# A change to a kernel

A Trainium2 kernel in Tile for eight cores. Each change is traced through the code before it is run; then its result is given, and at the end why.

## The inputs

From the reference program:

~~~python
D_MODEL = 1024
BATCH = 1
SEQ = 512
DEPTH = 2
CTX_LEN = 256
GRID_W = 64
N_EVEN = (DEPTH + 1) // 2
N_ODD = DEPTH // 2
EPS = 1e-6
RET_HEADS = 4
RET_HEAD_DIM = D_MODEL // 8
RET_W = RET_HEADS * RET_HEAD_DIM
RET_CHUNK = 128
ROPE_BASE = 10000.0
ROPE_PAIRS = (RET_HEAD_DIM // 8, 3 * RET_HEAD_DIM // 16, 3 * RET_HEAD_DIM // 16)
CONV_CH = D_MODEL // 2
CONV_K = 31
EVEN_IN = 4 * RET_W + 2 * CONV_CH
EVEN_MIX = RET_W + CONV_CH
POOL_CH = D_MODEL // 2
POOL_WINDOWS = (2, 4, 8, 16)
POOL_GROUPS = len(POOL_WINDOWS)
POOL_GC = POOL_CH // POOL_GROUPS
SG_CH = D_MODEL // 2
SG_GROUPS = 4
SG_GC = SG_CH // SG_GROUPS
SG_CHUNK = 128
ODD_IN = POOL_CH + 2 * SG_CH
ODD_MIX = POOL_CH + SG_CH
D_FF = ((8 * D_MODEL // 3 + 255) // 256) * 256
kernel_name = 'hybrid_retention_conformer_pool_gmlp_prefix_dit'
_first_inputs = setup_float32
_narrow_inputs = setup_float32
~~~

The reference program's inputs, by name, type and shape, before any split over the cores:

~~~text
x: bfloat16 [1, 512, 1024]
c: bfloat16 [1, 1024]
ctx: bfloat16 [1, 256, 1024]
c_ctx: bfloat16 [1024]
ada_w: bfloat16 [2, 1024, 6144]
ada_b: bfloat16 [2, 6144]
norm_w: bfloat16 [2, 2, 1024]
even_w_in: bfloat16 [1, 1024, 3072]
even_w_out: bfloat16 [1, 1024, 1024]
ret_decay_logit: bfloat16 [1, 2, 4]
conv_dw_w: bfloat16 [1, 31, 512]
conv_ln_w: bfloat16 [1, 512]
conv_ln_b: bfloat16 [1, 512]
odd_w_in: bfloat16 [1, 1024, 1536]
odd_w_out: bfloat16 [1, 1024, 1024]
pool_w: bfloat16 [1, 4, 128, 128]
pool_scale: bfloat16 [1, 512]
sg_ln_w: bfloat16 [1, 512]
sg_ln_b: bfloat16 [1, 512]
sg_w: bfloat16 [1, 4, 128, 128]
sg_b: bfloat16 [1, 4, 128]
ffn_w_gate: bfloat16 [2, 1024, 2816]
ffn_w_up: bfloat16 [2, 1024, 2816]
ffn_w_down: bfloat16 [2, 2816, 1024]
final_norm_w: bfloat16 [1024]
~~~

## The kernel

This version passes the check below. Parts that the changes do not touch are left out, as marked.

~~~python
import numpy as np
import ml_dtypes
import concourse.bass as bass
from concourse import mybir
BF = mybir.dt.bfloat16
F32 = mybir.dt.float32
AF = mybir.ActivationFunctionType
OP = mybir.AluOpType
G = [list(range(8))]
ALL = ("core_a", "core_b", "hbm")
EPS = 1e-6
POOL_WINDOWS = (2, 4, 8, 16)
def input_shard_spec():
    return {
        "ffn_w_gate": (None, None, ALL),
        "ffn_w_up": (None, None, ALL),
        "ffn_w_down": (None, ALL, None),
    }
def _rope_tables():
    l, lc = 512, 256
    pairs = (16, 24, 24)
    t = np.arange(l)
    xs = (np.full(l, float(lc)), (t // 64).astype(np.float64), (t % 64).astype(np.float64))
    cs = (np.arange(lc).astype(np.float64), np.zeros(lc), np.zeros(lc))
    def ang(ps):
        out = []
        for p, n in zip(ps, pairs):
            freq = 10000.0 ** (-np.arange(n) / n)
            out.append(p[:, None] * freq[None, :])
        return np.concatenate(out, axis=1)
# ... lines 31 to 35 left out
def _pool_tables():
    L = 512
    A = np.zeros((4, L, L))
# ... lines 39 to 56 left out
def kernel(tc, ins, outs):
    nc = tc.nc
    V, A, GP, PE, SP = nc.vector, nc.scalar, nc.gpsimd, nc.tensor, nc.sync
# ... lines 60 to 74 left out
    ET = mybir.EngineType
# ... lines 76 to 81 left out
    ):
        cur = [P]
        def T(shape, dt, name):
            return cur[0].tile(shape, dt, name=name)
        def TP(shape, dt, name):
            return P.tile(shape, dt, name=name)
        pctr = [0]
        def PS(shape, dt=F32, b=None):
            if b is None:
                b = pctr[0] % 7
                pctr[0] += 1
            return PSP.tile(shape, dt, name="ps", tag=f"ps{b}")
        def bank(b=None):
            return PS([128, 512], b=b)
        def dep(i, on):
            tc.add_manual_dep(i.ins, on.ins.name, mybir.DependencyInfo(mybir.DependencyClass.Sync, mybir.DependencyReason.DATA), reason="dma order")
        bulk = []
        depth = [3]
        gate_on = [None]
        def bload(t, src):
            i = SP.dma_start(out=t, in_=src)
            if len(bulk) >= depth[0]:
                dep(i, bulk[-depth[0]])
            if gate_on[0] is not None:
                dep(i, gate_on[0])
                gate_on[0] = None
            bulk.append(i)
            return i
        def act(out, in_, func, **kw):
            return A.activation(out=out, in_=in_, func=func, **kw)
        def tt(out, a, b, op):
            return V.tensor_tensor(out=out, in0=a, in1=b, op=op)
        def ts(out, a, s1, op0, s2=None, op1=None):
            if op1 is None:
                return V.tensor_scalar(out=out, in0=a, scalar1=s1, scalar2=None, op0=op0)
            return V.tensor_scalar(out=out, in0=a, scalar1=s1, scalar2=s2, op0=op0, op1=op1)
        def stt(out, a, s1, b, op0, op1, **kw):
            return V.scalar_tensor_tensor(out=out, in0=a, scalar=s1, in1=b, op0=op0, op1=op1, **kw)
        LNEXP = "natural_log_exp_and_others"
        epool = tc.sbuf_pool(name="early", bufs=1)
        cur[0] = epool.__enter__()
        big = T([128, 12, 1024], BF, "big")
        hT = T([128, 8, 768], BF, "hT")
        xt = big[:, 0:6, :]
        xn = big[:, 6:12, :]
        cvec = T([16, 128], BF, "cvec")
        vecA = T([34, 128], BF, "vecA")
        vecB = T([26, 128], BF, "vecB")
        idp = TP([128, 2, 128], BF, "idp")
        ident = idp[:, 0, :]
        permt = idp[:, 1, :]
        It = T([128, 896], F32, "It")
        xv = ins["x"][0].rearrange("(i p) d -> p i d", p=128)
        SP.dma_start(out=cvec[0:8, :], in_=ins["c"].rearrange("o (k p) -> (o k) p", p=128))
        SP.dma_start(out=cvec[8:16, :], in_=ins["c_ctx"].rearrange("(k p) -> k p", p=128))
        SP.dma_start(out=idp[:], in_=ident_d[:])
        SP.dma_start(out=xt[:, 0:2, :], in_=xv[:, 0:2, :])
        GP.iota(It[:], pattern=[[1, 896]], base=-384, channel_multiplier=0, allow_small_or_imprecise_dtypes=True)
        A.preload_act_table_set(LNEXP)
        epst = TP([128, 1], F32, "epst")
        onet = TP([128, 1], F32, "onet")
        ones = TP([128, 128], BF, "ones")
        junk = TP([128, 512], BF, "junk")
# ... lines 145 to 148 left out
        wbank = WPS.tile([128, 512], F32, name="wbank")
        def warm(n):
            for _ in range(n):
                PE.matmul(wbank[:], lhsT=ones[:], rhs=junk[:], start=True, stop=True)
        pid = nc.partition_id()
# ... lines 154 to 166 left out
        ada0a = T([128, 8, 256], BF, "ada0a")
        SP.dma_start(out=ada0a[:], in_=adak[0][:, :, bass.ds(pid * 256, 256)])
        SP.dma_start(out=basec[:], in_=base_d[bass.ds(pid, 1)].rearrange("o p f -> (o p) f"))
        bulk.append(SP.dma_start(out=xt[:, 2:4, :], in_=xv[:, 2:4, :]))
        GP.dma_start(out=cw[0:16, 0:64], in_=ins["conv_dw_w"][0][0:16, bass.ds(pid * 64, 64)])
        GP.dma_start(out=cw[0:15, 64:128], in_=ins["conv_dw_w"][0][16:31, bass.ds(pid * 64, 64)])
        GP.dma_start(out=vecB[0:4, :], in_=ins["pool_scale"].rearrange("o (k p) -> (o k) p", p=128))
        GP.dma_start(out=vecB[4:8, :], in_=ins["sg_ln_w"].rearrange("o (k p) -> (o k) p", p=128))
        GP.dma_start(out=vecB[8:12, :], in_=adab[0][bass.ds(pid * 4 + 16, 4), :])
        GP.dma_start(out=vecB[12:18, :], in_=adab[1][bass.ds(pid * 6, 6), :])
        GP.dma_start(out=vecB[18:22, :], in_=ins["conv_ln_w"].rearrange("o (k p) -> (o k) p", p=128))
        GP.dma_start(out=vecB[22:26, :], in_=ins["conv_ln_b"].rearrange("o (k p) -> (o k) p", p=128))
        ewi = ins["even_w_in"][0].rearrange("(k p) n -> p k n", p=128)
        wab = T([128, 8, 128], BF, "wab")
        wk = T([128, 8, 128], BF, "wk")
        wq = T([128, 8, 128], BF, "wq")
        wv = T([128, 8, 128], BF, "wv")
        wgg = T([128, 8, 128], BF, "wgg")
        ktab = T([128, 2, 768], BF, "ktab")
        xo = T([64, 1024], BF, "xo")
        ada0b = T([128, 8, 512], BF, "ada0b")
        ewo = T([128, 8, 1024], BF, "ewo")
        ada1 = T([128, 8, 768], BF, "ada1")
        sgw = T([64, 4, 128], BF, "sgw")
        def loads_1():
            bload(wab[:, :, 0:64], ewi[:, :, bass.ds(pid * 64 + 2048, 64)])
            bload(wab[:, :, 64:128], ewi[:, :, bass.ds(pid * 64 + 2560, 64)])
            bload(wk[:], ewi[:, :, bass.ds(hd * 128 + 512, 128)])
# ... lines 195 to 208 left out
            bload(sgw[:], ins["sg_w"][0].rearrange("g q p -> q g p")[bass.ds(sh * 64, 64), :, :])
        def load_ffn(i, part=None, prev=None):
            al = TP if i == 0 else T
            if part in (None, 0):
                wg_ = al([128, 8, 352], BF, f"fwg{i}")
                wu_ = al([128, 8, 352], BF, f"fwu{i}")
                wd_ = al([128, 3, 1024], BF, f"fwd{i}")
            else:
                wg_, wu_, wd_ = prev
            for hf in range(2):
                for w_, nm in ((wg_, "ffn_w_gate"), (wu_, "ffn_w_up")):
                    if part in (None, hf):
                        bload(w_[:, 4 * hf:4 * hf + 4], ins[nm][i].rearrange("(k p) n -> p k n", p=128)[:, 4 * hf:4 * hf + 4])
            if part in (None, 1):
                bload(wd_[:, 0:2, :], ins["ffn_w_down"][i][0:256, :].rearrange("(k p) n -> p k n", p=128))
                bload(wd_[0:96, 2, :], ins["ffn_w_down"][i][256:352, :])
            return wg_, wu_, wd_
        def sigm(t, w):
            act(t, t, AF.Exp, scale=-1.0)
            act(t, t, AF.Ln, bias=w)
            act(t, t, AF.Exp, scale=-1.0)
# ... lines 230 to 234 left out
        V.tensor_copy(out=cs[:], in_=cps[:])
# ... lines 236 to 239 left out
        V.reciprocal(out=ce[:], in_=ce[:])
# ... lines 241 to 245 left out
        vA = TP([128, 34], F32, "vA")
# ... lines 247 to 250 left out
        def sq_act(i):
            act(sqj[:], xt[:, i, :], AF.Square, accum_out=ssq[:, i:i + 1])
        def sq_dve(i):
            stt(sqv[:], xt[:, i, :], 1.0, xt[:, i, :], OP.mult, OP.mult, accum_out=ssq[:, i:i + 1])
        def rst_of(i):
            act(rst[:, i:i + 2], ssq[:, i:i + 2], AF.Ln, scale=1.0 / 1024, bias=epst[:])
            act(rst[:, i:i + 2], rst[:, i:i + 2], AF.Exp, scale=-0.5)
        def xnorm(i):
            ts(xn[:, i, :], xt[:, i, :], rst[:, i:i + 1], OP.mult)
# ... lines 260 to 269 left out
        V.tensor_copy(out=lgt[:], in_=lgb16[:])
# ... lines 271 to 283 left out
        V.tensor_copy(out=vA[:], in_=vAp[:])
# ... lines 285 to 294 left out
        ffn0 = load_ffn(0, 0)
        with tc.collective(replica_groups=G, shared_outs=[modA[:]], sems=1) as cc:
            inc = cc.remote_dma_broadcast_einops(modA[:], modAs[:], remote_sem=cc.sems[0], repeat="R p j v -> S p R j v")
            cc.wait_inc(cc.sems[0], inc, acquire=[modA[:]])
        tpb = [PS([128, 2, 512], BF, b=3 + j) for j in range(4)]
        def xT(k, i):
            PE.transpose(tpb[k // 2][:, k % 2, 128 * i:128 * i + 128], xn[:, i, 128 * k:128 * k + 128], ident)
# ... lines 302 to 308 left out
        GP.tensor_tensor(out=Dc[:], in0=c1[:], in1=c2[:], op=OP.add)
# ... lines 310 to 314 left out
        V.tensor_copy(out=cwT[:], in_=cwps[:])
        cdg = T([128, 16, 64], BF, "cdg")
        GP.tensor_tensor(out=cdg[:], in0=i2[:].unsqueeze(1).to_broadcast([128, 16, 64]), in1=cwT[:].unsqueeze(2).to_broadcast([128, 16, 64]), op=OP.mult)
# ... lines 318 to 340 left out
        def hqv(k):
            return hq[:, k, :, bass.ds(sh, 1), :].rearrange("p S o i -> p S (o i)")
        def v32(t):
            return t.rearrange("p (S i) -> p S i", i=32)
# ... lines 345 to 366 left out
        V.tensor_copy(out=U2[64:128, 0:511], in_=U2[0:64, 16:527])
# ... lines 368 to 388 left out
        def qtv(a):
            return ktv[:, a, :, bass.ds(sh, 1), :].rearrange("p S o i -> p S (o i)")
# ... lines 391 to 402 left out
        with tc.collective(replica_groups=G, shared_outs=[crecv[:]], sems=1) as cc:
            inc = cc.remote_dma_broadcast_einops(crecv[:], csend[:].rearrange("p (S t) -> p S t", t=64), remote_sem=cc.sems[0], rearrange="R p S t -> S p R t")
            cc.wait_inc(cc.sems[0], inc, acquire=[crecv[:]])
        for k in range(8):
            if k % 2 == 0:
# ... lines 408 to 410 left out
        def dview(j):
            src, s0 = (Ds, 384 - 128 * j) if j < 4 else (Dc, 128 - 128 * (j - 4))
            return src[:, s0:s0 + 512].rearrange("p (s u) -> p s u", u=64)[:, :, 0:32]
        vsb = T([128, 6, 128], BF, "vsb")
        ssb = T([128, 6, 256], BF, "ssb")
        def vmm(hf):
            vp_ = PS([128, 3, 128], b=5 if hf == 0 else 0)
            for i in range(3):
                for k in range(8):
                    c0 = (3 * hf + i) * 128
                    PE.matmul(vp_[:, i, :], lhsT=hT[:, k, c0:c0 + 128], rhs=wv[:, k, :], start=(k == 0), stop=(k == 7))
            return vp_
        def score(jj, b):
            sp_ = PS([128, 2, 256], b=b)
            for u in range(2):
                j = 2 * jj + u
                PE.matmul(sp_[:, u, :], lhsT=kro[:, 128 * j:128 * j + 128], rhs=qro[:], start=True, stop=True)
            return sp_
        def smul(jj, sp_):
            for u in range(2):
                j = 2 * jj + u
                tt(v32(ssb[:, j, :]), v32(sp_[:, u, :]), dview(j), OP.mult)
# ... lines 433 to 451 left out
        cce = T([64, 8, 64], F32, "cce")
        tt(cce[:], crecv[:], cmu[:].unsqueeze(1).to_broadcast([64, 8, 64]), OP.subtract)
        csq = T([64, 8, 64], BF, "csq")
        act(csq[:], cce[:], AF.Square)
        smul(1, s1_)
        act(vsb[:, 3:6, :], vp1[:], AF.Copy)
        s2_ = score(2, 6)
        cst2 = PS([64, 64], b=1)
        for r in range(8):
            PE.matmul(cst2[:], lhsT=ones[0:64, 0:64], rhs=csq[:, r, :], start=(r == 0), stop=(r == 7))
        crs = T([64, 64], F32, "crs")
        act(crs[:], cst2[:], AF.Ln, scale=1.0 / 512, bias=epst[0:64, :])
        act(crs[:], crs[:], AF.Exp, scale=-0.5)
        vBp = PS([128, 26], BF, b=5)
        PE.transpose(vBp[:], vecB[:], ident[0:26, 0:26])
        vB = TP([128, 26], F32, "vB")
        def mods(name, w, nb, vrow, b=None):
            p_ = PS([128, nb], b=b)
            for j in range(nb):
                for k in range(8):
                    PE.matmul(p_[:, j:j + 1], lhsT=w[:, k, 128 * j:128 * j + 128], rhs=scT[:, k, 0:1], start=(k == 0), stop=(k == 7))
            s_ = T([128, nb], F32, name + "s")
            tt(s_[:], p_[:], vB[:, vrow:vrow + nb], OP.add)
            d_ = TP([128, 8, nb], F32, name)
            with tc.collective(replica_groups=G, shared_outs=[d_[:]], sems=1) as cc:
                inc = cc.remote_dma_broadcast_einops(d_[:], s_[:], remote_sem=cc.sems[0], repeat="R p j -> S p R j")
                cc.wait_inc(cc.sems[0], inc, acquire=[d_[:]])
            return d_[:].rearrange("p r j -> p (r j)")
        V.tensor_copy(out=vB[:], in_=vBp[:])
        smul(2, s2_)
        mB = mods("modB", ada0b, 4, 8, b=4)
# ... lines 483 to 495 left out
        yr = T([128, 256], F32, "yr")
        act(yr[:], y2[:], AF.Ln, scale=1.0 / 128, bias=epst[:])
        act(yr[:], yr[:], AF.Exp, scale=-0.5)
        rsend = T([128, 8, 32], BF, "rsend")
        tt(cpk[:], cpk[:], vB[:, 18:22].unsqueeze(2).to_broadcast([128, 4, 64]), OP.mult)
        ri = tt(rsend[:].rearrange("p S i -> p (S i)"), yg[:], yr[:], OP.mult)
        mixT = T([128, 8, 64], BF, "mixT")
        rrecv = T([128, 8, 32], BF, "rrecv")
        with tc.collective(replica_groups=G, shared_outs=[rrecv[:]], sems=1) as cc:
            inc = cc.remote_dma_broadcast_einops(rrecv[:], rsend[:], remote_sem=cc.sems[0], rearrange="R p S t -> S p R t")
            cc.wait_inc(cc.sems[0], inc, acquire=[rrecv[:]])
        rrv = rrecv[:].rearrange("p (h s) i -> p h (s i)", s=2)
        gate_on[0] = ri
        load_ffn(0, 1, ffn0)
        mC = mods("modC", ada1, 6, 12, b=2)
        wtp = PS([64, 8, 64], BF, b=5)
        for g in range(4):
            for b in range(2):
                PE.transpose(wtp[:, 2 * g + b, :], sgw[:, g, 64 * b:64 * b + 64], ident[0:64, 0:64])
        wT = TP([64, 8, 64], BF, "wT")
        tt(cpk[:], cpk[:], vB[:, 22:26].unsqueeze(2).to_broadcast([128, 4, 64]), OP.add)
        csg = T([128, 4, 64], F32, "csg")
        ts(csg[:], cpk[:], -40.0, OP.max)
        sigm(csg[:], onet[:])
        xops = PS([128, 8, 64], BF, b=3)
        for k in range(8):
            PE.transpose(xops[:, k, :], xo[:, 128 * k:128 * k + 128], ident[0:64, 0:64])
        x0 = TP([128, 8, 64], F32, "x0")
        act(x0[:], xops[:], AF.Copy)
        tt(mixT[:, 4:8, :], cpk[:], csg[:], OP.mult)
        V.tensor_copy(out=mixT[:, 0:4, :], in_=rrv)
        V.tensor_copy(out=wT[:], in_=wtp[:])
        def scale_vec(name, sc, nw):
            a = T([128, 8], F32, name)
            ts(a[:], sc, 1.0, OP.add)
            tt(a[:], a[:], nw, OP.mult)
            return a
        def bc(v, n, w=64):
            return v.unsqueeze(2).to_broadcast([128, n, w])
        def norm_begin(name, b):
            return PS([128, 65], b=b), P.tile([128, 8, 64], BF, name=name + "sq", tag="nsq")
        def norm_mm(st):
            for k in range(8):
                PE.matmul(st[0][:, 0:64], lhsT=ones[:], rhs=st[1][:, k, :], start=(k == 0), stop=(k == 7))
        def proj_first(w, rhs, ks, bks):
            ops_ = [PS([128, 4, 64], b=b) for b in bks]
            for n, k in enumerate(ks):
                for d in range(8):
                    PE.matmul(ops_[d // 4][:, d % 4, :], lhsT=w[:, k, 128 * d:128 * d + 128], rhs=rhs[:, k, :], start=(n == 0 and d % 4 == 0), stop=False, skip_group_check=True)
            return ops_
        def proj_second(name, ops_, w, rhs, ks, gate, xin, Av, b):
            x1 = TP([128, 8, 64], F32, name)
            xA = P.tile([128, 8, 64], BF, name=name + "A", tag="xA")
            st = norm_begin(name, b)
            for hh in range(2):
                for d in range(4 * hh, 4 * hh + 4):
                    for n, k in enumerate(ks):
                        PE.matmul(ops_[hh][:, d % 4, :], lhsT=w[:, k, 128 * d:128 * d + 128], rhs=rhs[:, k, :], start=False, stop=(n == 3 and d % 4 == 3), skip_group_check=True)
            for hh in range(2):
                a, b = 4 * hh, 4 * hh + 4
                for d in range(a, b):
                    stt(x1[:, d, :], ops_[hh][:, d % 4, :], gate[:, d:d + 1], xin[:, d, :], OP.mult, OP.add)
                tt(xA[:, a:b, :], x1[:, a:b, :], bc(Av[:, a:b], 4), OP.mult)
                act(st[1][:, a:b, :], x1[:, a:b, :], AF.Square)
            norm_mm(st)
            return x1, xA, st
        def ffn(l, xA, st, Bv, gate, wts, then, early, late):
            wg_, wu_, wd_ = wts
            FB = [(0, 128), (128, 128), (256, 96)]
            hall = cur[0].tile([128, 8, 8, 64], BF, name=f"hall{l}", tag="hall")
            rall = cur[0].tile([128, 8, 64], F32, name=f"rall{l}", tag="rall")
            rs = P.tile([128, 64], F32, name=f"rs{l}", tag="rs")
            bb = T([128, 8], BF, f"bb{l}")
            V.tensor_copy(out=bb[:], in_=Bv)
            act(rs[:], st[0][:, 0:64], AF.Ln, scale=1.0 / 1024, bias=epst[:])
            ri_ = act(rs[:], rs[:], AF.Exp, scale=-0.5)
            A.preload_act_table_set("silu_and_others")
            if then is not None:
                gate_on[0] = ri_
                then()
            with tc.collective(replica_groups=G, shared_outs=[hall[:], rall[:]], sems=3) as cc:
                for q in range(2):
                    inc = cc.remote_dma_broadcast_einops(hall[:, 4 * q:4 * q + 4], xA[:, 4 * q:4 * q + 4, :], remote_sem=cc.sems[q], repeat="R p k t -> S p k R t")
                    cc.wait_inc(cc.sems[q], inc, acquire=[hall[:, 4 * q:4 * q + 4]])
                inc = cc.remote_dma_broadcast_einops(rall[:], rs[:], remote_sem=cc.sems[2], repeat="R p t -> S p R t")
                cc.wait_inc(cc.sems[2], inc, acquire=[rall[:]])
            rv = rall[:].rearrange("p r t -> p (r t)")
            warm(3)
            bps = PS([128, 6], b=6)
            for f, (f0, fn) in enumerate(FB):
                for u, w in enumerate((wg_, wu_)):
                    for k in range(8):
                        PE.matmul(bps[0:fn, 2 * f + u:2 * f + u + 1], lhsT=w[:, k, f0:f0 + fn], rhs=bb[:, k:k + 1], start=(k == 0), stop=(k == 7))
            bs = T([128, 6], F32, f"bs{l}")
            V.tensor_copy(out=bs[:, 0:4], in_=bps[:, 0:4])
            V.tensor_copy(out=bs[0:96, 4:6], in_=bps[0:96, 4:6])
            if early is not None:
                early()
            warm(3)
            banks = [[bank(2 * f + u) for u in range(2)] for f in range(3)]
            for q in range(2):
                for f, (f0, fn) in enumerate(FB):
                    for u, w in enumerate((wg_, wu_)):
                        for k in range(4 * q, 4 * q + 4):
                            PE.matmul(banks[f][u][0:fn, :], lhsT=w[:, k, f0:f0 + fn], rhs=hall[:, k].rearrange("p r t -> p (r t)"), start=(k == 0), stop=(k == 7))
            hid = cur[0].tile([128, 3, 512], BF, name=f"hid{l}", tag="hid")
            sl = cur[0].tile([128, 3, 512], BF, name=f"sl{l}", tag="sl")
            g1 = cur[0].tile([128, 3, 512], F32, name=f"g1{l}", tag="g1")
            u1 = cur[0].tile([128, 3, 512], F32, name=f"u1{l}", tag="u1")
            for f, (f0, fn) in enumerate(FB):
                tt(g1[0:fn, f, :], banks[f][0][0:fn, :], rv[0:fn], OP.mult)
                act(sl[0:fn, f, :], g1[0:fn, f, :], AF.Silu, bias=bs[0:fn, 2 * f:2 * f + 1])
                tt(u1[0:fn, f, :], banks[f][1][0:fn, :], rv[0:fn], OP.mult)
                stt(hid[0:fn, f, :], u1[0:fn, f, :], bs[0:fn, 2 * f + 1:2 * f + 2], sl[0:fn, f, :], OP.add, OP.mult)
            A.preload_act_table_set(LNEXP)
            rss = cur[0].tile([128, 8, 512], BF, name=f"rss{l}", tag="rss")
            PIECES = [(0, 2), (2, 4), (4, 6), (6, 7), (7, 8)]
            rsr = [cur[0].tile([128, 8, b - a, 64], BF, name=f"rsr{l}_{a}", tag=f"rsr{a}") for a, b in PIECES]
            dn = {}
            def d01(ds_):
                for d in ds_:
                    dn[d] = bank(d if d < 6 else d - 6)
                    for f in range(2):
                        PE.matmul(dn[d][:], lhsT=wd_[:, f, 128 * d:128 * d + 128], rhs=hid[:, f, :], start=(f == 0), stop=False)
            d01(range(0, 4))
            with tc.collective(replica_groups=G, shared_outs=[r[:] for r in rsr], sems=5) as cc:
                for pc, (a, b) in enumerate(PIECES):
                    if pc > 1:
                        d01(range(a, b))
                    for d in range(a, b):
                        PE.matmul(dn[d][:], lhsT=wd_[0:96, 2, 128 * d:128 * d + 128], rhs=hid[0:96, 2, :], start=False, stop=True)
                    if b - a == 2:
                        act(rss[:, a, :], dn[a][:], AF.Copy, scale=gate[:, a:a + 1])
                        li = ts(rss[:, a + 1, :], dn[a + 1][:], gate[:, a + 1:a + 2], OP.mult)
                    elif a % 2 == 0:
                        act(rss[:, a, :], dn[a][:], AF.Copy, scale=gate[:, a:a + 1])
                    else:
                        li = ts(rss[:, a, :], dn[a][:], gate[:, a:a + 1], OP.mult)
                    inc = cc.remote_dma_broadcast_einops(rsr[pc][:], rss[:, a:b].rearrange("p d (S t) -> p d S t", t=64), remote_sem=cc.sems[pc], rearrange="R p d S t -> S p R d t")
                    cc.wait_inc(cc.sems[pc], inc, acquire=[rsr[pc][:]])
                    if pc == 2 and late is not None:
                        late()
            return PIECES, rsr, li
        ops0 = proj_first(ewo, mixT, (4, 5, 6, 7), (0, 1))
        A01 = scale_vec("A01", mB[:, 16:24], vA[:, 8:16])
        x1, xA, st = proj_second("x1", ops0, ewo, mixT, (0, 1, 2, 3), mB[:, 0:8], x0, A01, 6)
        epool.__exit__(None, None, None)
        lpool = tc.sbuf_pool(name="late", bufs=1, reuse_waits="tile")
        cur[0] = lpool.__enter__()
        owi = T([128, 8, 1536], BF, "owi")
        owo = T([128, 8, 1024], BF, "owo")
        owik = ins["odd_w_in"][0].rearrange("(k p) n -> p k n", p=128)
        owok = ins["odd_w_out"][0].rearrange("(k p) n -> p k n", p=128)
        sgbr = T([1, 4, 64], BF, "sgbr")
        sglnb = T([1, 512], BF, "sglnb")
        plw = T([128, 4, 128], BF, "plw")
        pown = T([64, 4, 64], BF, "pown")
        phalo = T([8, 2, 4, 64], BF, "phalo")
        fwb = T([64, 1024], BF, "fwb")
        def loads_2():
            for k in range(0, 8, 2):
                bload(owi[:, k:k + 2, :], owik[:, k:k + 2, :])
            bload(sgbr[:], ins["sg_b"][0].rearrange("(o g) q -> o g q", o=1)[:, :, bass.ds(sh * 64, 64)])
            bload(sglnb[:], ins["sg_ln_b"][:, :])
        def loads_3():
            bload(plw[:], ins["pool_w"][0].rearrange("g c d -> c g d"))
            bload(pown[:], own_d[bass.ds(pid, 1)].rearrange("o p g t -> (o p) g t"))
            bload(phalo[:], halo_d[bass.ds(pid, 1)].rearrange("o p s g t -> (o p) s g t"))
            for k in (0, 2, 4, 6):
                bload(owo[:, k:k + 2, :], owok[:, k:k + 2, :])
        brow = T([1, 8, 192], BF, "brow")
        bbm = T([128, 8], BF, "bbm")
        rws = T([1, 4, 64], BF, "rws")
        def early0():
            V.tensor_copy(out=bbm[:], in_=mC[:, 0:8])
            rwp = PS([1, 4, 64], b=6)
            for g in range(4):
                for b in range(2):
                    PE.matmul(rwp[:, g, :], lhsT=ones[0:64, 0:1], rhs=wT[:, 2 * g + b, :], start=(b == 0), stop=(b == 1))
            V.tensor_copy(out=rws[:], in_=rwp[:])
        def late0():
            brp = PS([1, 192], b=6)
            for k in range(8):
                PE.matmul(brp[:], lhsT=bbm[:, k:k + 1], rhs=owi[:, k, bass.ds(pid * 192, 192)], start=(k == 0), stop=(k == 7))
            brs = T([1, 192], BF, "brs")
            V.tensor_copy(out=brs[:], in_=brp[:])
            box["brs"] = brs
        box = {}
        PCS, rsr, li = ffn(0, xA, st, mB[:, 8:16], mB[:, 24:32], ffn0, loads_2, early0, late0)
        brs = box["brs"]
        with tc.collective(replica_groups=G, shared_outs=[brow[:]], sems=1) as cc:
            inc = cc.remote_dma_broadcast_einops(brow[:], brs[:], remote_sem=cc.sems[0], repeat="R p f -> S p R f")
            cc.wait_inc(cc.sems[0], inc, acquire=[brow[:]])
        browv = brow[:].rearrange("o r f -> o (r f)")
        gate_on[0] = li
        loads_3()
        ffn1 = load_ffn(1)
        bload(fwb[:], ins["final_norm_w"].rearrange("(o d) -> o d", o=1).to_broadcast([64, 1024]))
        A10 = scale_vec("A10", mC[:, 8:16], vA[:, 16:24])
        A11 = scale_vec("A11", mC[:, 32:40], vA[:, 24:32])
        x2 = TP([128, 8, 64], F32, "x2")
        h1 = P.tile([128, 8, 64], BF, name="h1", tag="xA")
        st = norm_begin("x2", 6)
        sbk = {}
        def sums(pc):
            a, b = PCS[pc]
            sbk[pc] = PS([128, b - a, 64], b=2 + pc % 2)
            for r in range(8):
                PE.matmul(sbk[pc][:], lhsT=ident, rhs=rsr[pc][:, r], start=(r == 0), stop=(r == 7))
        def xpc(pc):
            a, b = PCS[pc]
            tt(x2[:, a:b, :], sbk[pc][:], x1[:, a:b, :], OP.add)
            tt(h1[:, a:b, :], x2[:, a:b, :], bc(A10[:, a:b], b - a), OP.mult)
            act(st[1][:, a:b, :], x2[:, a:b, :], AF.Square)
        pp = PS([64, 512], b=4)
        vp = PS([64, 512], b=5)
        upb = {}
        def inp(pc):
            a, b = PCS[pc]
            if pc == 0:
                upb[0] = PS([128, 4, 64], b=0)
            for k in range(a, b):
                PE.matmul(pp[:], lhsT=h1[:, k, :], rhs=owi[:, k, 0:512], start=(k == 0), stop=False)
                PE.matmul(vp[:], lhsT=h1[:, k, :], rhs=owi[:, k, 1024:1536], start=(k == 0), stop=False)
                for c in range(4):
                    PE.matmul(upb[0][:, c, :], lhsT=owi[:, k, 512 + 128 * c:640 + 128 * c], rhs=h1[:, k, :], start=(k == 0 and c == 0), stop=False, skip_group_check=True)
        sums(0)
        xpc(0)
        for pc in range(1, 5):
            sums(pc)
            xpc(pc)
            inp(pc - 1)
        inp(4)
        up = upb[0]
        norm_mm(st)
        PE.matmul(st[0][:, 64:65], lhsT=junk[:, 0:128], rhs=ones[:, 0:1], start=True, stop=False)
        for k in range(8):
            PE.matmul(st[0][0:64, 64:65], lhsT=st[1][:, k, :], rhs=ones[:, 0:1], start=False, stop=False, skip_group_check=True)
        PE.matmul(st[0][:, 64:65], lhsT=junk[:, 0:128], rhs=ones[:, 0:1], start=False, stop=True)
        tps = PS([128, 4, 64], b=1)
        for g in range(4):
            PE.matmul(tps[:, g, :], lhsT=sglnb[:, 128 * g:128 * g + 128], rhs=rws[:, g, :], start=True, stop=False)
            PE.matmul(tps[:, g, :], lhsT=ones[0:1, :], rhs=sgbr[:, g, :], start=False, stop=True)
        rsl = T([128, 65], F32, "rsl")
        rsx = T([128, 65], F32, "rsx")
# ... lines 741 to 757 left out
        pcs = T([64, 512], BF, "pcs")
        ts(pcs[:], pp[:], rsT, OP.mult)
        bst = T([64, 6], F32, "bst")
        bag = T([64, 2], F32, "bag")
        V.bn_stats(out=bst[:], in_=vg[:])
        V.bn_aggr(out=bag[:], in_=bst[:])
        vms = T([64, 2], F32, "vms")
        act(vms[:, 1:2], bag[:, 1:2], AF.Ln, bias=epst[0:64, :])
        act(vms[:, 1:2], vms[:, 1:2], AF.Exp, scale=-0.5)
        ts(vms[:, 0:1], bag[:, 0:1], -1.0, OP.mult)
        uw = T([128, 4, 64], F32, "uw")
        utt = T([128, 4, 64], F32, "utt")
        vall = T([64, 8, 512], BF, "vall")
        vst = T([64, 8, 2], F32, "vst")
        hL = T([8, 8, 512], BF, "hL")
        hR = T([8, 8, 512], BF, "hR")
        with tc.collective(replica_groups=G, shared_outs=[vall[:], hL[:], hR[:], vst[:]], sems=4) as cc:
            for i, (dst, src) in enumerate(((hL[:], pcs[56:64, :]), (hR[:], pcs[0:8, :]), (vall[:], vg[:]), (vst[:], vms[:]))):
                inc = cc.remote_dma_broadcast_einops(dst, src, remote_sem=cc.sems[i], repeat="R p f -> S p R f")
                cc.wait_inc(cc.sems[i], inc, acquire=[dst])
        tt(utt[:], uT[:], tps[:], OP.mult)
        tt(uw[:], uT[:], vB[:, 4:8].unsqueeze(2).to_broadcast([128, 4, 64]), OP.mult)
        mix1 = T([128, 8, 64], BF, "mix1")
        mp = PS([128, 4, 64], b=0)
# ... lines 782 to 793 left out
        ops1 = proj_first(owo, mix1, (0, 1, 2, 3), (3, 4))
        vsel = T([64, 2, 2], F32, "vsel")
        V.tensor_copy(out=vsel[:], in_=vst[:, bass.ds(hd * 2, 2), :])
# ... lines 797 to 799 left out
        for b in range(2):
            ts(wTs[:, b], wTv[:, :, b, :], vsel[:, b, 1:2], OP.mult)
            ts(mub[:, b], ones[0:64, :], vsel[:, b, 0:1], OP.mult)
        gp_ = PS([128, 4, 64], b=5)
        for g in range(4):
            for b in range(2):
                PE.matmul(gp_[:, g, :], lhsT=vall[:, bass.ds(hd * 2 + b, 1), 128 * g:128 * g + 128].rearrange("p o f -> p (o f)"), rhs=wTs[:, b, g, :], start=(b == 0), stop=False)
                PE.matmul(gp_[:, g, :], lhsT=mub[:, b], rhs=wTs[:, b, g, :], start=False, stop=(b == 1))
        tt(uw[:], gp_[:], uw[:], OP.mult)
        tt(mix1[:, 4:8, :], uw[:], utt[:], OP.add)
        x3, xA, st = proj_second("x3", ops1, owo, mix1, (4, 5, 6, 7), mC[:, 16:24], x2, A11, 6)
        xh = T([128, 8, 64], BF, "xh")
        xl = T([128, 8, 64], BF, "xl")
        def early1():
            V.tensor_copy(out=xh[:], in_=x3[:])
            tt(xl[:], x3[:], xh[:], OP.subtract)
        PCS, rsr, li = ffn(1, xA, st, mC[:, 24:32], mC[:, 40:48], ffn1, None, early1, None)
        fps = [PS([64, 512], b=2), PS([64, 512], b=3)]
        fss = T([64, 2], F32, "fss")
        fj = T([64, 512], BF, "fj")
        def fo(d):
            return fps[d // 4][:, 128 * (d % 4):128 * (d % 4) + 128]
        for pc, (a, b) in enumerate(PCS):
            for d in range(a, b):
                PE.matmul(fo(d), lhsT=xh[:, d, :], rhs=ident, start=True, stop=False)
                PE.matmul(fo(d), lhsT=xl[:, d, :], rhs=ident, start=False, stop=False)
                for r in range(8):
                    PE.matmul(fo(d), lhsT=rsr[pc][:, r, d - a, :], rhs=ident, start=False, stop=(r == 7))
            if b == 4 or b == 8:
                act(fj[:], fps[b // 4 - 1][:], AF.Square, accum_out=fss[:, b // 4 - 1:b // 4])
        fr = T([64, 1], F32, "fr")
        tt(fr[:], fss[:, 0:1], fss[:, 1:2], OP.add)
        act(fr[:], fr[:], AF.Ln, scale=1.0 / 1024, bias=epst[0:64, :])
        act(fr[:], fr[:], AF.Exp, scale=-0.5)
        ys = T([64, 2, 512], BF, "ys")
        yall = T([64, 2, 8, 512], BF, "yall")
        for q in range(2):
            stt(ys[:, q, :], fps[q][:], fr[:], fwb[:, 512 * q:512 * q + 512], OP.mult, OP.mult)
        with tc.collective(replica_groups=G, shared_outs=[yall[:]], sems=2) as cc:
            for q in range(2):
                inc = cc.remote_dma_broadcast_einops(yall[:, q], ys[:, q, :], remote_sem=cc.sems[q], repeat="R p f -> S p R f")
                cc.wait_inc(cc.sems[q], inc, acquire=[yall[:, q]])
        for q in range(2):
            SP.dma_start(out=out[0].rearrange("(r p) d -> p r d", p=64)[:, :, 512 * q:512 * q + 512], in_=yall[:, q])
        lpool.__exit__(None, None, None)
~~~

## The check

Each version is built for the chip and then run in the instruction-level simulator with its race detector on. The run must end, and the outputs must be finite and agree with the reference within bounds. A version can fail by a data race, a semaphore race, a deadlock, NaN or inf, wrong values, a read of memory that it has not written, or a refusal by the build. The simulator fills memory that was never written with NaN and refuses most reads of bytes that still belong to an earlier tile. Tile gives a tile its slot at its first write; tiles of one tag take their slots in the order in which the code first writes them, while other ready work may be reordered; a deadlock over slots is found when the kernel is built. The race detector takes semaphore waits and drains, with what follows from them, as order. Queue order serves between TensorE's matmuls and transposes, except in the row-tile case below; on another engine it does not order a compute instruction's write after an earlier compute instruction's read, whatever the distance. It also counts as data races, when nothing orders them, two engines on one PSUM bank and 32-partition quadrant, reads included; two matmuls from different row tiles of one tiling mode into one bank and quadrant; and two Pool instructions in which different Q7 cores both read or both write the same 16 partitions, the cores being counted from each operand's start partition. A wait on an engine's compute instruction covers its earlier compute instructions. Most reads of SBUF or PSUM bytes last written under another tensor's name are refused, padding included.

## Change 1, to the kernel above

~~~diff
--- before.py
+++ after.py
@@ -126,7 +126,7 @@
         xn = big[:, 6:12, :]
         cvec = T([16, 128], BF, "cvec")
         vecA = T([34, 128], BF, "vecA")
-        vecB = T([26, 128], BF, "vecB")
+        vecB = T([34, 128], BF, "vecB")
         idp = TP([128, 2, 128], BF, "idp")
         ident = idp[:, 0, :]
         permt = idp[:, 1, :]
@@ -176,6 +176,7 @@
         GP.dma_start(out=vecB[12:18, :], in_=adab[1][bass.ds(pid * 6, 6), :])
         GP.dma_start(out=vecB[18:22, :], in_=ins["conv_ln_w"].rearrange("o (k p) -> (o k) p", p=128))
         GP.dma_start(out=vecB[22:26, :], in_=ins["conv_ln_b"].rearrange("o (k p) -> (o k) p", p=128))
+        GP.dma_start(out=vecB[26:34, :], in_=ins["final_norm_w"].rearrange("(k p) -> k p", p=128))
         ewi = ins["even_w_in"][0].rearrange("(k p) n -> p k n", p=128)
         wab = T([128, 8, 128], BF, "wab")
         wk = T([128, 8, 128], BF, "wk")
@@ -462,9 +463,9 @@
         crs = T([64, 64], F32, "crs")
         act(crs[:], cst2[:], AF.Ln, scale=1.0 / 512, bias=epst[0:64, :])
         act(crs[:], crs[:], AF.Exp, scale=-0.5)
-        vBp = PS([128, 26], BF, b=5)
-        PE.transpose(vBp[:], vecB[:], ident[0:26, 0:26])
-        vB = TP([128, 26], F32, "vB")
+        vBp = PS([128, 34], BF, b=5)
+        PE.transpose(vBp[:], vecB[:], ident[0:34, 0:34])
+        vB = TP([128, 34], F32, "vB")
         def mods(name, w, nb, vrow, b=None):
             p_ = PS([128, nb], b=b)
             for j in range(nb):
@@ -507,12 +508,6 @@
         rrv = rrecv[:].rearrange("p (h s) i -> p h (s i)", s=2)
         gate_on[0] = ri
         load_ffn(0, 1, ffn0)
-        mC = mods("modC", ada1, 6, 12, b=2)
-        wtp = PS([64, 8, 64], BF, b=5)
-        for g in range(4):
-            for b in range(2):
-                PE.transpose(wtp[:, 2 * g + b, :], sgw[:, g, 64 * b:64 * b + 64], ident[0:64, 0:64])
-        wT = TP([64, 8, 64], BF, "wT")
         tt(cpk[:], cpk[:], vB[:, 22:26].unsqueeze(2).to_broadcast([128, 4, 64]), OP.add)
         csg = T([128, 4, 64], F32, "csg")
         ts(csg[:], cpk[:], -40.0, OP.max)
@@ -524,7 +519,6 @@
         act(x0[:], xops[:], AF.Copy)
         tt(mixT[:, 4:8, :], cpk[:], csg[:], OP.mult)
         V.tensor_copy(out=mixT[:, 0:4, :], in_=rrv)
-        V.tensor_copy(out=wT[:], in_=wtp[:])
         def scale_vec(name, sc, nw):
             a = T([128, 8], F32, name)
             ts(a[:], sc, 1.0, OP.add)
@@ -543,7 +537,7 @@
                 for d in range(8):
                     PE.matmul(ops_[d // 4][:, d % 4, :], lhsT=w[:, k, 128 * d:128 * d + 128], rhs=rhs[:, k, :], start=(n == 0 and d % 4 == 0), stop=False, skip_group_check=True)
             return ops_
-        def proj_second(name, ops_, w, rhs, ks, gate, xin, Av, b):
+        def proj_second(name, ops_, w, rhs, ks, gate, xin, Av, b, bias):
             x1 = TP([128, 8, 64], F32, name)
             xA = P.tile([128, 8, 64], BF, name=name + "A", tag="xA")
             st = norm_begin(name, b)
@@ -557,16 +551,33 @@
                     stt(x1[:, d, :], ops_[hh][:, d % 4, :], gate[:, d:d + 1], xin[:, d, :], OP.mult, OP.add)
                 tt(xA[:, a:b, :], x1[:, a:b, :], bc(Av[:, a:b], 4), OP.mult)
                 act(st[1][:, a:b, :], x1[:, a:b, :], AF.Square)
+            fin = bias()
             norm_mm(st)
+            fin()
             return x1, xA, st
-        def ffn(l, xA, st, Bv, gate, wts, then, early, late):
+        FB = [(0, 128), (128, 128), (256, 96)]
+        def ffn_bias(l, wts, Bv):
             wg_, wu_, wd_ = wts
-            FB = [(0, 128), (128, 128), (256, 96)]
+            bb = T([128, 8], BF, f"bb{l}")
+            bs = TP([128, 6], F32, f"bs{l}")
+            def prep():
+                V.tensor_copy(out=bb[:], in_=Bv)
+            def run():
+                bps = PS([128, 6], b=2)
+                for f, (f0, fn) in enumerate(FB):
+                    for u, w in enumerate((wg_, wu_)):
+                        for k in range(8):
+                            PE.matmul(bps[0:fn, 2 * f + u:2 * f + u + 1], lhsT=w[:, k, f0:f0 + fn], rhs=bb[:, k:k + 1], start=(k == 0), stop=(k == 7))
+                def fin():
+                    V.tensor_copy(out=bs[:, 0:4], in_=bps[:, 0:4])
+                    V.tensor_copy(out=bs[0:96, 4:6], in_=bps[0:96, 4:6])
+                return fin
+            return bs, prep, run
+        def ffn(l, xA, st, bs, gate, wts, then, early):
+            wg_, wu_, wd_ = wts
             hall = cur[0].tile([128, 8, 8, 64], BF, name=f"hall{l}", tag="hall")
             rall = cur[0].tile([128, 8, 64], F32, name=f"rall{l}", tag="rall")
             rs = P.tile([128, 64], F32, name=f"rs{l}", tag="rs")
-            bb = T([128, 8], BF, f"bb{l}")
-            V.tensor_copy(out=bb[:], in_=Bv)
             act(rs[:], st[0][:, 0:64], AF.Ln, scale=1.0 / 1024, bias=epst[:])
             ri_ = act(rs[:], rs[:], AF.Exp, scale=-0.5)
             A.preload_act_table_set("silu_and_others")
@@ -580,18 +591,7 @@
                 inc = cc.remote_dma_broadcast_einops(rall[:], rs[:], remote_sem=cc.sems[2], repeat="R p t -> S p R t")
                 cc.wait_inc(cc.sems[2], inc, acquire=[rall[:]])
             rv = rall[:].rearrange("p r t -> p (r t)")
-            warm(3)
-            bps = PS([128, 6], b=6)
-            for f, (f0, fn) in enumerate(FB):
-                for u, w in enumerate((wg_, wu_)):
-                    for k in range(8):
-                        PE.matmul(bps[0:fn, 2 * f + u:2 * f + u + 1], lhsT=w[:, k, f0:f0 + fn], rhs=bb[:, k:k + 1], start=(k == 0), stop=(k == 7))
-            bs = T([128, 6], F32, f"bs{l}")
-            V.tensor_copy(out=bs[:, 0:4], in_=bps[:, 0:4])
-            V.tensor_copy(out=bs[0:96, 4:6], in_=bps[0:96, 4:6])
-            if early is not None:
-                early()
-            warm(3)
+            early()
             banks = [[bank(2 * f + u) for u in range(2)] for f in range(3)]
             for q in range(2):
                 for f, (f0, fn) in enumerate(FB):
@@ -633,12 +633,19 @@
                         li = ts(rss[:, a, :], dn[a][:], gate[:, a:a + 1], OP.mult)
                     inc = cc.remote_dma_broadcast_einops(rsr[pc][:], rss[:, a:b].rearrange("p d (S t) -> p d S t", t=64), remote_sem=cc.sems[pc], rearrange="R p d S t -> S p R d t")
                     cc.wait_inc(cc.sems[pc], inc, acquire=[rsr[pc][:]])
-                    if pc == 2 and late is not None:
-                        late()
             return PIECES, rsr, li
         ops0 = proj_first(ewo, mixT, (4, 5, 6, 7), (0, 1))
         A01 = scale_vec("A01", mB[:, 16:24], vA[:, 8:16])
-        x1, xA, st = proj_second("x1", ops0, ewo, mixT, (0, 1, 2, 3), mB[:, 0:8], x0, A01, 6)
+        bs0, prep0, run0 = ffn_bias(0, ffn0, mB[:, 8:16])
+        prep0()
+        x1, xA, st = proj_second("x1", ops0, ewo, mixT, (0, 1, 2, 3), mB[:, 0:8], x0, A01, 6, run0)
+        mC = mods("modC", ada1, 6, 12, b=4)
+        wtp = PS([64, 8, 64], BF, b=5)
+        for g in range(4):
+            for b in range(2):
+                PE.transpose(wtp[:, 2 * g + b, :], sgw[:, g, 64 * b:64 * b + 64], ident[0:64, 0:64])
+        wT = TP([64, 8, 64], BF, "wT")
+        V.tensor_copy(out=wT[:], in_=wtp[:])
         epool.__exit__(None, None, None)
         lpool = tc.sbuf_pool(name="late", bufs=1, reuse_waits="tile")
         cur[0] = lpool.__enter__()
@@ -651,7 +658,6 @@
         plw = T([128, 4, 128], BF, "plw")
         pown = T([64, 4, 64], BF, "pown")
         phalo = T([8, 2, 4, 64], BF, "phalo")
-        fwb = T([64, 1024], BF, "fwb")
         def loads_2():
             for k in range(0, 8, 2):
                 bload(owi[:, k:k + 2, :], owik[:, k:k + 2, :])
@@ -666,42 +672,32 @@
         brow = T([1, 8, 192], BF, "brow")
         bbm = T([128, 8], BF, "bbm")
         rws = T([1, 4, 64], BF, "rws")
+        A10 = T([128, 8], F32, "A10")
+        A11 = T([128, 8], F32, "A11")
+        rwp = {}
         def early0():
+            pass
+        def early0b():
             V.tensor_copy(out=bbm[:], in_=mC[:, 0:8])
-            rwp = PS([1, 4, 64], b=6)
-            for g in range(4):
-                for b in range(2):
-                    PE.matmul(rwp[:, g, :], lhsT=ones[0:64, 0:1], rhs=wT[:, 2 * g + b, :], start=(b == 0), stop=(b == 1))
-            V.tensor_copy(out=rws[:], in_=rwp[:])
-        def late0():
-            brp = PS([1, 192], b=6)
-            for k in range(8):
-                PE.matmul(brp[:], lhsT=bbm[:, k:k + 1], rhs=owi[:, k, bass.ds(pid * 192, 192)], start=(k == 0), stop=(k == 7))
-            brs = T([1, 192], BF, "brs")
-            V.tensor_copy(out=brs[:], in_=brp[:])
-            box["brs"] = brs
-        box = {}
-        PCS, rsr, li = ffn(0, xA, st, mB[:, 8:16], mB[:, 24:32], ffn0, loads_2, early0, late0)
-        brs = box["brs"]
-        with tc.collective(replica_groups=G, shared_outs=[brow[:]], sems=1) as cc:
-            inc = cc.remote_dma_broadcast_einops(brow[:], brs[:], remote_sem=cc.sems[0], repeat="R p f -> S p R f")
-            cc.wait_inc(cc.sems[0], inc, acquire=[brow[:]])
+            for a_, i_, v_ in ((A10, 8, 16), (A11, 32, 24)):
+                ts(a_[:], mC[:, i_:i_ + 8], 1.0, OP.add)
+                tt(a_[:], a_[:], vA[:, v_:v_ + 8], OP.mult)
+        PCS, rsr, li = ffn(0, xA, st, bs0, mB[:, 24:32], ffn0, loads_2, early0b)
         browv = brow[:].rearrange("o r f -> o (r f)")
         gate_on[0] = li
         loads_3()
-        ffn1 = load_ffn(1)
-        bload(fwb[:], ins["final_norm_w"].rearrange("(o d) -> o d", o=1).to_broadcast([64, 1024]))
-        A10 = scale_vec("A10", mC[:, 8:16], vA[:, 16:24])
-        A11 = scale_vec("A11", mC[:, 32:40], vA[:, 24:32])
         x2 = TP([128, 8, 64], F32, "x2")
         h1 = P.tile([128, 8, 64], BF, name="h1", tag="xA")
-        st = norm_begin("x2", 6)
         sbk = {}
         def sums(pc):
             a, b = PCS[pc]
-            sbk[pc] = PS([128, b - a, 64], b=2 + pc % 2)
-            for r in range(8):
-                PE.matmul(sbk[pc][:], lhsT=ident, rhs=rsr[pc][:, r], start=(r == 0), stop=(r == 7))
+            if pc == 1:
+                sbk[pc] = PS([128, b - a, 64], b=3)
+                for r in range(8):
+                    PE.matmul(sbk[pc][:], lhsT=ident, rhs=rsr[pc][:, r], start=(r == 0), stop=(r == 7))
+            else:
+                sbk[pc] = T([128, b - a, 64], F32, f"sred{pc}")
+                V.tensor_reduce(out=sbk[pc][:].rearrange("p d t -> p (d t)"), in_=rsr[pc][:].rearrange("p r d t -> p (d t) r"), axis=mybir.AxisListType.X, op=OP.add)
         def xpc(pc):
             a, b = PCS[pc]
             tt(x2[:, a:b, :], sbk[pc][:], x1[:, a:b, :], OP.add)
@@ -719,13 +715,24 @@
                 PE.matmul(vp[:], lhsT=h1[:, k, :], rhs=owi[:, k, 1024:1536], start=(k == 0), stop=False)
                 for c in range(4):
                     PE.matmul(upb[0][:, c, :], lhsT=owi[:, k, 512 + 128 * c:640 + 128 * c], rhs=h1[:, k, :], start=(k == 0 and c == 0), stop=False, skip_group_check=True)
-        sums(0)
-        xpc(0)
-        for pc in range(1, 5):
+        brp = PS([1, 192], b=6)
+        for k in range(8):
+            PE.matmul(brp[:], lhsT=bbm[:, k:k + 1], rhs=owi[:, k, bass.ds(pid * 192, 192)], start=(k == 0), stop=(k == 7))
+        rwp = PS([1, 4, 64], b=2)
+        for g in range(4):
+            for b in range(2):
+                PE.matmul(rwp[:, g, :], lhsT=ones[0:64, 0:1], rhs=wT[:, 2 * g + b, :], start=(b == 0), stop=(b == 1))
+        brs = T([1, 192], BF, "brs")
+        act(brs[:], brp[:], AF.Copy)
+        act(rws[:], rwp[:], AF.Copy)
+        with tc.collective(replica_groups=G, shared_outs=[brow[:]], sems=1) as cc:
+            inc = cc.remote_dma_broadcast_einops(brow[:], brs[:], remote_sem=cc.sems[0], repeat="R p f -> S p R f")
+            cc.wait_inc(cc.sems[0], inc, acquire=[brow[:]])
+        st = norm_begin("x2", 6)
+        for pc in range(5):
             sums(pc)
             xpc(pc)
-            inp(pc - 1)
-        inp(4)
+            inp(pc)
         up = upb[0]
         norm_mm(st)
         PE.matmul(st[0][:, 64:65], lhsT=junk[:, 0:128], rhs=ones[:, 0:1], start=True, stop=False)
@@ -764,7 +771,8 @@
         vms = T([64, 2], F32, "vms")
         act(vms[:, 1:2], bag[:, 1:2], AF.Ln, bias=epst[0:64, :])
         act(vms[:, 1:2], vms[:, 1:2], AF.Exp, scale=-0.5)
-        ts(vms[:, 0:1], bag[:, 0:1], -1.0, OP.mult)
+        gate_on[0] = ts(vms[:, 0:1], bag[:, 0:1], -1.0, OP.mult)
+        ffn1 = load_ffn(1)
         uw = T([128, 4, 64], F32, "uw")
         utt = T([128, 4, 64], F32, "utt")
         vall = T([64, 8, 512], BF, "vall")
@@ -807,34 +815,40 @@
                 PE.matmul(gp_[:, g, :], lhsT=mub[:, b], rhs=wTs[:, b, g, :], start=False, stop=(b == 1))
         tt(uw[:], gp_[:], uw[:], OP.mult)
         tt(mix1[:, 4:8, :], uw[:], utt[:], OP.add)
-        x3, xA, st = proj_second("x3", ops1, owo, mix1, (4, 5, 6, 7), mC[:, 16:24], x2, A11, 6)
-        xh = T([128, 8, 64], BF, "xh")
-        xl = T([128, 8, 64], BF, "xl")
+        bs1, prep1, run1 = ffn_bias(1, ffn1, mC[:, 24:32])
+        prep1()
+        x3, xA, st = proj_second("x3", ops1, owo, mix1, (4, 5, 6, 7), mC[:, 16:24], x2, A11, 6, run1)
+        fwv = T([128, 8], F32, "fwv")
         def early1():
-            V.tensor_copy(out=xh[:], in_=x3[:])
-            tt(xl[:], x3[:], xh[:], OP.subtract)
-        PCS, rsr, li = ffn(1, xA, st, mC[:, 24:32], mC[:, 40:48], ffn1, None, early1, None)
-        fps = [PS([64, 512], b=2), PS([64, 512], b=3)]
-        fss = T([64, 2], F32, "fss")
-        fj = T([64, 512], BF, "fj")
-        def fo(d):
-            return fps[d // 4][:, 128 * (d % 4):128 * (d % 4) + 128]
+            V.tensor_copy(out=fwv[:], in_=vB[:, 26:34])
+        PCS, rsr, li = ffn(1, xA, st, bs1, mC[:, 40:48], ffn1, None, early1)
+        x4 = T([128, 8, 64], F32, "x4")
+        yw = T([128, 8, 64], BF, "yw")
+        sq4 = T([128, 8, 64], BF, "sq4")
+        rst4 = PS([64, 1], b=6)
+        ytp = [PS([64, 512], BF, b=b) for b in (4, 5)]
         for pc, (a, b) in enumerate(PCS):
+            if pc in (1, 3, 4):
+                sb_ = PS([128, b - a, 64], b=(2, 3)[pc % 2])
+                for r in range(8):
+                    PE.matmul(sb_[:], lhsT=ident, rhs=rsr[pc][:, r], start=(r == 0), stop=(r == 7))
+            else:
+                sb_ = T([128, b - a, 64], F32, f"sfin{pc}")
+                V.tensor_reduce(out=sb_[:].rearrange("p d t -> p (d t)"), in_=rsr[pc][:].rearrange("p r d t -> p (d t) r"), axis=mybir.AxisListType.X, op=OP.add)
+            tt(x4[:, a:b, :], sb_[:], x3[:, a:b, :], OP.add)
+            act(sq4[:, a:b, :], x4[:, a:b, :], AF.Square)
+            tt(yw[:, a:b, :], x4[:, a:b, :], bc(fwv[:, a:b], b - a), OP.mult)
             for d in range(a, b):
-                PE.matmul(fo(d), lhsT=xh[:, d, :], rhs=ident, start=True, stop=False)
-                PE.matmul(fo(d), lhsT=xl[:, d, :], rhs=ident, start=False, stop=False)
-                for r in range(8):
-                    PE.matmul(fo(d), lhsT=rsr[pc][:, r, d - a, :], rhs=ident, start=False, stop=(r == 7))
-            if b == 4 or b == 8:
-                act(fj[:], fps[b // 4 - 1][:], AF.Square, accum_out=fss[:, b // 4 - 1:b // 4])
+                PE.matmul(rst4[:], lhsT=sq4[:, d, :], rhs=ones[:, 0:1], start=(d == 0), stop=(d == 7))
+            for d in range(a, b):
+                PE.transpose(ytp[d // 4][:, 128 * (d % 4):128 * (d % 4) + 128], yw[:, d, :], ident)
         fr = T([64, 1], F32, "fr")
-        tt(fr[:], fss[:, 0:1], fss[:, 1:2], OP.add)
-        act(fr[:], fr[:], AF.Ln, scale=1.0 / 1024, bias=epst[0:64, :])
+        act(fr[:], rst4[:], AF.Ln, scale=1.0 / 1024, bias=epst[0:64, :])
         act(fr[:], fr[:], AF.Exp, scale=-0.5)
         ys = T([64, 2, 512], BF, "ys")
         yall = T([64, 2, 8, 512], BF, "yall")
-        for q in range(2):
-            stt(ys[:, q, :], fps[q][:], fr[:], fwb[:, 512 * q:512 * q + 512], OP.mult, OP.mult)
+        act(ys[:, 0, :], ytp[0][:], AF.Copy, scale=fr[:])
+        ts(ys[:, 1, :], ytp[1][:], fr[:], OP.mult)
         with tc.collective(replica_groups=G, shared_outs=[yall[:]], sems=2) as cc:
             for q in range(2):
                 inc = cc.remote_dma_broadcast_einops(yall[:, q], ys[:, q, :], remote_sem=cc.sems[q], repeat="R p f -> S p R f")
~~~

### Trace

1. Hunks in order.
   - `vecB` grows from 26 to 34 rows and `vB` from 26 to 34 columns; `vBp` (bank 5) becomes [128, 34].
   - One Pool DMA puts `final_norm_w` into rows 26:34.
   - `modC` (bank 2 to 4) and `wtp`/`wT` move from before `csg` to after `proj_second("x1")`.
   - `proj_second` takes `bias`. `ffn_bias` holds `bb`, `bs` (now in P) and `bps` (bank 6 to 2).
   - `ffn` loses its bias block, two `warm(3)` calls and `late`.
   - `A10`/`A11`/`bbm` are written in `early0b`. `brp` (bank 6), `rwp` (bank 2) and the `brow` collective follow `ffn(0)`.
   - `sums` uses bank 3 for piece 1 and `tensor_reduce` for the others. The loop becomes sums, xpc, inp.
   - `load_ffn(1)` moves after `vms`. The tail becomes `x4`, `yw`, `sq4`, `rst4` (bank 6), `ytp` (banks 4, 5); `fwb`, `xh`, `xl`, `fj` go.

2. Is `vecB` fully written before the transpose? Rows 0:4, 4:8, 8:12, 12:18, 18:22, 22:26 come from the existing DMAs, and 26:34 from `ins["final_norm_w"].rearrange("(k p) -> k p", p=128)`: 1024 = 8 x 128, so 8 rows. `ident[0:34, 0:34]` matches K = 34, and out [128, 34] takes 68 bytes of bank 5. `vB[p, 26+k]` holds weight 128k+p.

3. Moved `mods("modC", ada1, 6, 12, b=4)`: reads `ada1`, `scT`, `vB` columns 12:18. `ada1` and `sgw` are early tiles, and the block stands before `epool.__exit__`. Bank 4 was last named by `modB`, whose only printed reader is its add, and nothing printed in between names bank 4. Does any reader of `mC` or `wT` come sooner? `early0b` reads `mC[:, 0:8]` in `ffn(0)`, and `rwp` reads `wT` after that. Both follow the new writes. Late tiles over `ada1` bytes are ordered by the tile waits of the pool; these matmuls depend only on work put earlier, so no cycle forms.

4. `ffn_bias(0)`: `prep0` copies `mB[:, 8:16]` to `bb0`; `run0` issues 3 x 2 x 8 = 48 matmuls into bank 2, columns 0..5. Each column finishes its k = 0..7 group before the next `start=True`; the Trainium skill's PSUM page says a first matmul clears bits of the bank, not data, so finished columns survive. `ops_` groups stay in banks 0 and 1, untouched by bank 2's clears. Could `norm_mm` between `bias()` and `fin()` disturb anything? It writes bank 6. `fin` copies [128, 0:4] and [0:96, 4:6]. For f = 2, `fn` = 96, and the reads use `bs[0:96, 4:5]` and `5:6`. No unwritten row is read.

5. `ffn` call arity: (l, xA, st, bs, gate, wts, then, early). Call 0 gives `0, xA, st, bs0, mB[:, 24:32], ffn0, loads_2, early0b`; call 1 gives `1, xA, st, bs1, mC[:, 40:48], ffn1, None, early1`. Eight each. `FB` is in the enclosing scope. `bank(2 * f + u)` then takes banks 0..5; `bps` on bank 2 was released by `fin`, whose copies have no dependence on later banks. The removed `warm` calls touched only `wbank`.

6. Slot order over bank 6 in the middle: `st` of x1, then `brp`, then `st` of x2. The x2 `st` is first written by `norm_mm` after the loop, so order of first write agrees with code. Bank 2, among the printed holders: `dn[2]`, `rwp`, then `bps` of x3. `pp` and `vp` are created early but first written in `inp(0)`, on banks 4 and 5 after `dn[4]`, `dn[5]`. Bank 0: `dn[6]` precedes `upb[0]`. Bank 3: `dn[3]`, then `sums(1)`. No slot waits on a later writer.

7. `brp` reads all 8 `owi` slices, loaded by `loads_2`, and `bbm` from `early0b`. `act(brs[:], brp[:], AF.Copy)` and the `rws` copy are ScalarE reads of PSUM into SBUF, legal. `brow` is acquired before `browv` readers, which lie in left-out lines or later. `rws` is written before the printed `tps` matmuls. Lines 741 to 757 and 782 to 793 are unseen and not guessed at.

8. `sums` by piece: shapes (0,2) reduce, (2,4) bank 3, (4,6), (6,7), (7,8) reduce. For piece 0 `rsr` is [128, 8, 2, 64]; "p r d t -> p (d t) r" merges d step 64 with t step 1 into 128 elements, r step 128 and count 8 innermost. Out is [128, 128] float32, so the sum of eight bf16 values is kept in float32. Piece 4: (d t) = 64, r step 64. VectorE reduces along the free axis, which this is. `xpc` then adds `x1`; at most one PSUM input.

9. Loop order: `inp(pc)` after `xpc(pc)`; piece 0 writes k = 0, 1 with `start` at k = 0; piece 4 does k = 7. The same k sequence results. `h1[:, k]` is written just before its reader.

10. `load_ffn(1)`: gate is the `ts` on `vms[:, 0:1]`, which depends on `bag`, not on any ffn1 weight. Readers are `run1` and the second ffn, both later. `bload` keeps its deps backward only. The tiles are late-pool ones with new names. Does a reader of `vms` wait on those loads? The `vall` collective takes `vms` directly, so no cycle.

11. `rsr` tags are reused by `ffn(1)`. Could a peer overwrite piece 0 while VectorE reduces it? The tile is in `shared_outs` and the reduce is one of its accessors, so the release covers VectorE as it did PE. The sections come in one order on all cores.

12. Tail values: `x4 = sum + x3`; `sq4` feeds `rst4` [64, 1] with start at d = 0 and stop at d = 7, alone in bank 6 after x3's `st`, which `rs` has read. `yw = x4 * fwv`. The transpose of [128, 64] by `ident` gives [64, 128], bf16 like its input, in 1024 bytes per bank; d = 0..3 go to bank 4 and d = 4..7 to bank 5, columns 128(d%4). `sb_`: piece 1 bank 3, piece 3 bank 3, piece 4 bank 2; piece 3's bank 3 waits for piece 1's add, which is earlier. The Trainium skill's PSUM page says 2-byte transposes write pairs; runs of 128 at even starts land correctly.

13. Scale: `fr = exp(-0.5 ln(ss/1024 + eps))`, per token [64, 1]; both halves of `ys` multiply by it. That is x4 * w * rstd, as before. `yw` adds one bf16 rounding, about 0.4 percent at worst, of the same order as the rounding of `ys`.

14. Space: late gains `x4` 2048, `yw` and `sq4` 2048, reduce tiles about 2560, and loses `fwb` 2048, `xh`/`xl` 2048, `fj` 1024: near +1.5 KiB. Printed late tiles come to about 163 KB, and P to some 35 KB, below 208 KiB; left-out tiles prevent an exact total.

15. Weighing: no printed line leads to a fault. The riskiest new access is `bps` and `rwp` sharing bank 2 with `dn` and `banks`; `fin` and `act(rws[:], rwp[:], AF.Copy)` release it without depending on later holders. The residual doubt is space and unseen lines. The forecast is a pass.

Verdict before the run: it passes the check (chance of passing: 81 in 100).

### Result

The version passed the check.

## Why change 1 passed

A near version deadlocked:

~~~text
concourse.bass_interp.DeadlockException: Deadlock detected!
Core 0, ins I-886, BassTilePoolBoundary (release boundary of pool early) from kernel.py::649 deadlocked waiting for instruction I-986, InstActivation from kernel.py::111 to complete in instruction I-886
Core 0, ins I-886, BassTilePoolBoundary (release boundary of pool early) from kernel.py::649 deadlocked waiting for instruction I-988, InstTensorScalarPtr from kernel.py::119 to complete in instruction I-886
Core 0, ins I-886, BassTilePoolBoundary (release boundary of pool early) from kernel.py::649 deadlocked waiting for instruction I-990, InstActivation from kernel.py::111 to complete in instruction I-886
[cut]
~~~

From that version to this one:

~~~diff
--- before.py
+++ after.py
@@ -560,5 +560,5 @@
             wg_, wu_, wd_ = wts
             bb = T([128, 8], BF, f"bb{l}")
-            bs = T([128, 6], F32, f"bs{l}")
+            bs = TP([128, 6], F32, f"bs{l}")
             def prep():
                 V.tensor_copy(out=bb[:], in_=Bv)
~~~

The weak place is the lifetime of `bs`. `ffn_bias(0, ...)` runs before `epool.__exit__(None, None, None)`, while `cur[0]` is still the early pool, and `ffn(0)` reads the tile after that exit: `act(sl[...], g1[...], AF.Silu, bias=bs[...])` and `stt(hid[...], u1[...], bs[...], ...)`. The line that keeps it right is `bs = TP([128, 6], F32, f"bs{l}")`, which takes the tile from `P`, a pool that this exit does not release. `bb` may stay with `T`, because its only readers, the matmuls of `run`, are issued inside `proj_second`, before the exit.

The near version differs only in `T` for `TP`. There `bs0` is an early tile with readers past the pool's end. Its message says that I-886, "release boundary of pool early", waits for I-986 and I-990 (InstActivation) and I-988 (InstTensorScalarPtr). These are likely the Silu activations and the `stt` calls. The other half of the cycle is not printed: likely those instructions, or something they need, must come after the boundary. The rule, that a pool's release waits for every accessor of its tiles, comes from the message and the Tile model.

On a chip. No chip run of this version is shown, and a pass in the simulator leaves that open.

The trace in hindsight. The forecast was right, but the trace missed the access that mattered most. Step 1 noted `bs` "now in P", and step 4 tested its columns and rows, never its readers after the early pool closes. Step 3 made the pool check for `ada1` and `sgw` only. Step 15 called banks under `bps` and `rwp` the riskiest; no run ties a fault to them.

Step 6's list for bank 2 begins at `dn[2]`; the x1 `bps` and `banks[1][0]` hold that bank earlier, and the order that the step gives holds.

The pass settles step 14's space doubt, and in the simulator step 13's rounding doubt. Step 7 set left-out lines aside; step 14's total was an estimate.

To carry over. When a change moves a tile's creation ahead of a pool's exit, list every later reader of that tile and check that its pool outlives the last one.
